# A change to a kernel

A Trainium2 kernel in raw Bass. Each change is traced through the code before it is run; then its result is given, and at the end why.

## The inputs

From the reference program:

~~~python
D_MODEL = 1024
BATCH = 1
SEQ = 512
DEPTH = 1
PLE_DIM = 256
SB_HEADS = 8
SB_HEAD_DIM = 64
SB_BLOCK = 128
RET_HEADS = 8
RET_QK_DIM = 64
RET_V_DIM = 128
RET_CHUNK = 128
ROPE_BASE = 10000.0
D_FF = 2816
CONV_WIDTH = 3
EPS = 1e-6
SB_W = SB_HEADS * SB_HEAD_DIM
RET_QK_W = RET_HEADS * RET_QK_DIM
RET_V_W = RET_HEADS * RET_V_DIM
IN_SPLITS = (SB_W, SB_W, SB_W, RET_QK_W, RET_QK_W, RET_V_W, RET_V_W, D_MODEL, D_MODEL)
D_IN = SB_W * 3 + RET_QK_W * 2 + RET_V_W * 2 + D_MODEL * 2
kernel_name = "hybrid_stickbreak_retention_convglu_ple"
_drawn_inputs = setup_inputs
def setup_inputs(seed: int = 0) -> dict:
    key = jax.random.key(seed)
    ks = jax.random.split(key, 20)
    def nrm(k, shape, fan_in):
        return jax.random.normal(k, shape, jnp.float32) * (fan_in ** -0.5)
    def gain(k, shape):
        return 1.0 + 0.1 * jax.random.normal(k, shape, jnp.float32)
    L = DEPTH
    return {
        "x": jax.random.normal(ks[0], (BATCH, SEQ, D_MODEL), jnp.float32),
        "p": jax.random.normal(ks[1], (DEPTH, BATCH, SEQ, PLE_DIM), jnp.float32),
        "g_mix": gain(ks[2], (L, D_MODEL)),
        "w_in": nrm(ks[3], (L, D_MODEL, D_IN), D_MODEL),
        "sb_q_gain": gain(ks[4], (L, SB_HEADS, SB_HEAD_DIM)),
        "sb_k_gain": gain(ks[5], (L, SB_HEADS, SB_HEAD_DIM)),
        "ret_norm_gain": gain(ks[6], (L, RET_HEADS, RET_V_DIM)),
        "w_branch_sb": nrm(ks[7], (L, SB_W, D_MODEL), SB_W),
        "w_branch_ret": nrm(ks[8], (L, RET_V_W, D_MODEL), RET_V_W),
        "w_out": nrm(ks[9], (L, D_MODEL, D_MODEL), D_MODEL),
        "g_ffn": gain(ks[10], (L, D_MODEL)),
        "w_up": nrm(ks[11], (L, D_MODEL, 2 * D_FF), D_MODEL),
        "conv_w": nrm(ks[12], (L, CONV_WIDTH, D_FF), CONV_WIDTH),
        "conv_b": 0.02 * jax.random.normal(ks[13], (L, D_FF), jnp.float32),
        "w_down": nrm(ks[14], (L, D_FF, D_MODEL), D_FF),
        "g_ple": gain(ks[15], (L, D_MODEL)),
        "w_ple_gate": nrm(ks[16], (L, D_MODEL, D_MODEL), D_MODEL),
        "w_ple_proj": nrm(ks[17], (L, PLE_DIM, D_MODEL), PLE_DIM),
    }
def setup_inputs(seed=0):
    import zlib
    import numpy as np
    out = dict(_drawn_inputs(seed))
    spreads = {}
    factors = {'sb_q_gain': 3.773, 'sb_k_gain': 3.613, 'conv_b': 6.035, 'g_ple': 3.797}
    for name, (base, spread) in spreads.items():
        noise = np.random.default_rng([zlib.crc32(name.encode()), seed]).standard_normal(out[name].shape)
        drawn = base * np.exp(spread * noise) if base else spread * noise
        out[name] = __import__('jax').numpy.asarray(drawn.astype(out[name].dtype))
    for name, factor in factors.items():
        out[name] = (out[name] * factor).astype(out[name].dtype)
    return out
~~~

## The kernel

This version passes the check below. Parts that the changes do not touch are left out, as marked.

~~~python
from contextlib import ExitStack
import concourse.bass as bass
from concourse import mybir
F32 = mybir.dt.float32
F32R = mybir.dt.float32r
I32 = mybir.dt.int32
ALU = mybir.AluOpType
ACT = mybir.ActivationFunctionType
P = 128
SEQ = 512
D = 1024
KD = D // P
NT = SEQ // P
PAIRS = 4
# ... lines 15 to 17 left out
RING = 3
SLOTS = 9
# ... lines 20 to 23 left out
GATE0 = PAIRS * SLOTS
MERGE0 = GATE0 + 6
OUT0 = MERGE0 + 4 * 6 + 2
UP0 = OUT0 + KD
# ... lines 28 to 31 left out
T_H, T_YR, T_YS = 0, 8, 16
# ... lines 33 to 49 left out
A_SG = (10, 14, 8)
# ... lines 51 to 62 left out
def build(nc, xT, pT, w_in, w_a, w_b, w_out, w_up, w_down, w_pg, w_pp, g_mix, g_ffn, g_ple, g_ret, g_sbq, g_sbk,
          conv_w, conv_b, consts, decay, rope, outT):
    with ExitStack() as ctx:
        def sb(name, shape, dt):
            return ctx.enter_context(nc.sbuf_tensor(name, shape, dt))
        def sem(name):
            return ctx.enter_context(nc.semaphore(name))
        hi = sb("hi", [P, N_TILES, SEQ], F32R)
        lo = sb("lo", [P, N_TILES, SEQ], F32R)
        fs = sb("fs", [P, N_F32, SEQ], F32)
# ... lines 73 to 87 left out
        bank = [ctx.enter_context(nc.psum_tensor(f"dense{b}", [P, SEQ], F32)) for b in range(3)]
# ... lines 89 to 92 left out
        s_whi, s_wlo, s_used = sem("s_whi"), sem("s_wlo"), sem("s_used")
# ... lines 94 to 109 left out
        s_ysum, s_yshi, s_yslo = sem("s_ysum"), sem("s_yshi"), sem("s_yslo")
# ... lines 111 to 113 left out
        s_yraw, s_ysq, s_ystat, s_yrs = sem("s_yraw"), sem("s_ysq"), sem("s_ystat"), sem("s_yrs")
        s_yqhi, s_yqlo = sem("s_yqhi"), sem("s_yqlo")
        s_silu, s_yn, s_yf, s_yrhi, s_yrlo = sem("s_silu"), sem("s_yn"), sem("s_yf"), sem("s_yrhi"), sem("s_yrlo")
        s_gate, s_sig, s_madd, s_mhi, s_mlo = sem("s_gate"), sem("s_sig"), sem("s_madd"), sem("s_mhi"), sem("s_mlo")
        s_read = sem("s_read")
        s_hsum, s_tsum, s_thi, s_tlo = sem("s_hsum"), sem("s_tsum"), sem("s_thi"), sem("s_tlo")
# ... lines 120 to 143 left out
        def read(tile):
            return tile - (OUT0 - 17)
# ... lines 146 to 182 left out
        def rv_bank(half):
            return bank[1 + half][:, :].rearrange("p (b h d) -> p h b d", b=2, h=2)
        def own(hd):
            return slice(64 * hd, 64 * hd + 64)
        def other(hd):
            return slice(64 - 64 * hd, 128 - 64 * hd)
        def by_head(hd):
            return (hi, lo)[hd]
        def sb_v(hd):
            return (hi if hd == 0 else lo)[:, T_SBV, :].rearrange("p (b t d) -> p b t d", b=NT, t=2)
        def v_turned(hd):
            return misc.rearrange("p (b h d) -> p b h d", b=NT, h=2)[:, :, hd, :]
        def quarter(t, row, col):
            return t[:, 4 * row:4 * row + 4, col * HALF:(col + 1) * HALF]
        def h_quarter(t, row, col):
            return quarter(t, row, col).rearrange("p (t u) n -> p t u n", u=2)
        def in_rows(tiles):
            return tiles.rearrange("p t (u n) -> p t u n", u=2)
# ... lines 201 to 207 stand in the diff
            return fs[:, A_SNAP, 0:HALF]
        def p5_copy():
            return fs[:, A_SNAP, HALF:SEQ]
        def region(n):
            return (z[:, 0, 0:HALF], z[:, 1, 0:HALF], aty[:, 0, 0:HALF], aty[:, 1, 0:HALF])[n - 1]
        def gate_half(m, t, half):
            return fs[:, A_SG[m % 3] + t, half * HALF:(half + 1) * HALF]
        def yq(t):
            return t[:, T_YQ:T_YQ + 2, :]
        def norm_y_pair():
            return fs[:, A_SQY:A_SQY + 5:4, :]
        block = ctx.enter_context(nc.Block())
        @block.sync
        def _(sp):
            def load(c, r, src, kt, first=False):
                if not first:
                    sp.wait_ge(s_wlo, c - 2)
                sp.dma_start(w_f[r][:, 0:kt, :], src).then_inc(s_wdma[r], 16)
# ... lines 226 to 251 left out
            def double(tile, done):
                for hd in range(2):
                    sp.dma_start(by_head(hd)[other(hd), tile, :].bitcast(F32), by_head(hd)[own(hd), tile, :].bitcast(F32)).then_inc(done, 16)
# ... lines 255 to 268 left out
            with sp.Fori(0, PAIRS - 1) as j:
# ... lines 270 to 278 left out
            for s in range(3, 7):
                pair_loads(PAIRS - 1, s)
            double_rq(PAIRS - 1)
            load(GATE0 + 3, 0, w_in[GATE0 + 3], 8)
            load(GATE0 + 4, 1, w_a[0], 4)
            load(GATE0 + 5, 2, w_b[0], 8)
            with sp.Fori(0, 2) as it:
                for mm in range(3):
                    c = MERGE0 + 12 * it + 4 * mm
                    m = 3 * it + (mm + 1)
                    load(c, (4 * mm) % RING, w_in[GATE0 + 2 + 2 * m], 8)
                    load(c + 1, (4 * mm + 1) % RING, w_in[GATE0 + 3 + 2 * m], 8)
                    load(c + 2, (4 * mm + 2) % RING, w_a[m], 4)
                    load(c + 3, (4 * mm + 3) % RING, w_b[m], 8)
            load(OUT0 - 2, 0, w_a[7], 4)
            load(OUT0 - 1, 1, w_b[7], 8)
            load(OUT0, OUT0 % RING, w_out[0], 8)
            with sp.Fori(0, 2) as it:
                for mm in range(3):
                    m = 3 * it + (mm + 1)
                    load(OUT0 + m, (OUT0 + 1 + mm) % RING, w_out[m], 8)
            load(OUT0 + 7, (OUT0 + 7) % RING, w_out[7], 8)
# ... lines 301 to 349 left out
        def _(pe):
# ... lines 351 to 355 left out
            def chunk(c, r, b, kt, tile0, hooks=None, k_first=0, last=True, before=None, halved=False, used=1):
                if halved:
                    pe.wait_ge(s_w1lo, 1)
                else:
                    pe.wait_ge(s_wlo, c + 1)
                out = bank[b][:, :]
                for k in range(kt):
                    if before and k in before:
                        pe.wait_ge(*before[k])
                    ins = split3(out, w_hi[r][:, k, :], w_lo[r][:, k, :], hi[:, tile0 + k, :],
                                 lo[:, tile0 + k, :], start=(k_first + k == 0), stop=(last and k == kt - 1))
                    if k == kt - 1:
                        ins.then_inc(s_used, used)
                    if hooks and k in hooks:
                        hooks[k]()
            def stat(w, src, done):
                return mm(misc, cst[:, w, :], fs[:, src, :], start=True, stop=True).then_inc(done, 1)
# ... lines 373 to 381 left out
            def stat_y(j):
# ... lines 383 to 387 left out
                ins.then_inc(s_ystat, 1)
# ... lines 389 to 486 left out
            def r_v(j, hooks, before):
                c = SLOTS * j + 7
                pe.wait_ge(s_wlo, c + 2)
                for step in range(2 * KD):
# ... lines 491 to 493 left out
                    for i in (2 * half, 2 * half + 1):
                        rows = slice(i * P, (i + 1) * P)
                        out = bank[1 + half][:, (i % 2) * 2 * P:(i % 2 + 1) * 2 * P]
                        w1, w0 = hi_ring[:, 1:3, k, :], lo_ring[:, 1:3, k, :]
                        ins = split3(out, hi[:, T_H + k, rows], lo[:, T_H + k, rows], w1, w0, start=(k == 0 and i % 2 == 0),
                                     stop=(k == KD - 1), skip=True)
                    if step == 2 * KD - 1:
                        ins.then_inc(s_used, 2)
# ... lines 502 to 512 left out
            def front(j, prev, first_chunk, tail=False):
# ... lines 514 to 520 left out
                for s in range(3):
                    free_bank(j, s)
                    chunk(first_chunk + s, s, s, KD, T_H, {k: places[s, k] for k in range(KD) if (s, k) in places})
            def back(j, prev):
# ... lines 525 to 541 left out
                for s in range(3, RAW_X):
# ... lines 543 to 547 left out
                    chunk(SLOTS * j + s, s % RING, s % 3, KD, T_X0 if prev is None else T_H, hooks)
# ... lines 549 to 557 left out
            chunk(0, 0, 0, KD, T_X0, before={k: (s_xlo, k + 1) for k in range(KD)})
            chunk(1, 1, 1, KD, T_X0, before={4: (s_wlo, 2)}, halved=True)
            chunk(2, 2, 2, KD, T_X0, {1: stat_x, 2: lambda: first_stat(0), 3: lambda: first_stat(1)})
            back(0, None)
            with pe.Fori(1, PAIRS) as j:
                front(j, j - 1, SLOTS * j)
                back(j, j - 1)
            last = PAIRS - 1
            front(PAIRS, last, GATE0, tail=True)
            pe.wait_ge(s_gate, 1)
            chunk(GATE0 + 3, 0, 0, KD, T_H, {5: lambda: stat_y(last)})
            def branch_a(c, r, b, **kw):
                chunk(c, r, b, 4, T_YS, **kw)
            def branch_b(c, r, b, before=None):
                chunk(c, r, b, KD, T_YR, before=before)
            def moving_h(row, col):
                return lambda t, k: quarter(t, row, col)[:, k, :]
            def moving_form(n):
                if n == 3:
                    return moving_h(0, 1)
                return lambda t, k: t[:, T_FORM[n] + k // 2, (k % 2) * HALF:(k % 2 + 1) * HALF]
            def product(out, r, k0, moving, start):
                for k in range(4):
                    ins = split3(out, w_hi[r][:, k0 + k, :], w_lo[r][:, k0 + k, :], moving(hi, k), moving(lo, k),
                                 start=(start and k == 0), stop=(k == 3), skip=True)
                ins.then_inc(s_prod, 1)
            pe.wait_ge(s_gate, 2)
            pe.wait_ge(s_yslo, PAIRS)
# ... lines 586 to 593 stand in the diff
                product(region(1), r1, 0, moving_h(0, 0), True)
                pe.wait_ge(s_form, 5 * i + 2)
                pe.wait_ge(s_tlo, 1)
                product(region(2), r2, 0, moving_form(1), True)
                pe.wait_ge(s_snap, 2 * i + 1)
                product(region(1), r1, 4, moving_h(1, 0), False)
                pe.wait_ge(s_form, 5 * i + 3)
                pe.wait_ge(s_tlo, 2)
                product(region(3), r3, 4, moving_form(2), True)
                pe.wait_ge(s_form, 5 * i + 4)
                pe.wait_ge(s_snap, 2 * i + 2)
                product(region(2), r1, 0, moving_h(1, 1), False)
                pe.wait_ge(s_wlo, c + 2)
                pe.wait_ge(s_tlo, 3)
                product(region(4), r2, 4, moving_form(4), True)
                pe.wait_ge(s_form, 5 * i + 5)
                pe.wait_ge(s_tlo, 4)
# ... lines 611 to 623 stand in the diff
                chunk(c, r, b, kt, tile0, **kw)
            def out_tile(m, b, **kw):
                tile(OUT0 + m, b, OUT0 + m, b, KD, T_M, **kw)
            out_tile(0, OUT0 % 3, before={k: (s_mlo, k + 1) for k in range(KD)})
            with pe.Fori(0, 2) as it:
                for q in range(3):
                    out_tile(3 * it + (q + 1), (OUT0 + q + 1) % 3)
            out_tile(7, (OUT0 + 7) % 3)
            def stat_res(n):
                pe.wait_ge(s_aclo, n)
                mm(misc, ones_r[:, :], hi[:, t_acc(n), :], start=True, stop=False)
                mm(misc, ones_r[:, :], lo[:, t_acc(n), :], start=False, stop=True).then_inc(s_rst, 1)
            def up(u, b, **kw):
                tile(UP0 + u, b, UP0 + u, b, KD, T_H, **kw)
            up(0, UP0 % 3, before={k: (s_relo, k + 1) for k in range(KD)})
            up(1, (UP0 + 1) % 3, hooks={1: lambda: stat_res(1)})
            with pe.Fori(0, 7) as it:
                for q in range(6):
                    up(6 * it + (q + 2), (UP0 + 2 + q) % 3)
            def down(m, b, before=None):
                pe.wait_ge(s_read, read(DOWN0 + m) - 3)
                for t in range(3):
                    k0 = sum(DOWN_K[:t])
                    chunk(DOWN0 + 3 * m + t, t, b, DOWN_K[t], T_G + k0, k_first=k0, last=(t == 2),
# ... lines 648 to 656 left out
            ple_tile(0, 0, KD, T_H, before={k: (s_relo, KD + k + 1) for k in range(KD)})
            ple_tile(1, 1, PB, T_P, hooks={0: lambda: stat_res(2)})
            for at in range(2, 2 * KD - 4):
                ple_tile(at, at, KD if at % 2 == 0 else PB, T_H if at % 2 == 0 else T_P)
            for m in (KD - 2, KD - 1):
                ple_tile(ple_place(m)[0], ple_place(m)[0], KD, T_H)
# ... lines 663 to 665 left out
            for half in range(2):
# ... lines 667 to 670 left out
                ins.then_inc(s_used, 1)
        @block.scalar
        def _(act):
            def run(out, src, func, done, **kw):
                return nc.scalar.activation(out, src, func, **kw).then_inc(done, 1)
# ... lines 676 to 680 left out
            def high(third, r, kt=8, first=False):
                act.wait_ge(s_wdma[r], 16 * (third + 1))
                if not first:
                    act.wait_ge(s_used, 3 * third + r - 2)
                nc.scalar.copy(w_hi[r][:, 0:kt, :], w_f[r][:, 0:kt, :]).then_inc(s_whi, 1)
            def raw_square(p):
# ... lines 687 to 689 left out
                run(fs[:, rows:rows + 2, :], fs[:, A_X + 2 * p:A_X + 2 * p + 2, :], ACT.Square, s_xsq)
            def first_square_of(t):
                act.wait_ge(s_used, t + 1)
                run(hi[:, T_FSQ + t, :], bank[t][:, :], ACT.Square, s_fsq)
                run(first_square(t), bank[t][:, :], ACT.Square, s_fsq)
            act.wait_ge(s_gmix, 16)
            for k in range(KD):
                if k == 0:
                    high(0, 0, first=True)
                if k % 2 == 0:
                    act.wait_ge(s_x[k // 2], 16)
                run(hi[:, T_X0 + k, :], fs[:, A_X + k, :], ACT.Identity, s_xhi, scale=gain[:, G_MIX + k, :])
            act.wait_ge(s_wdma[1], 16)
            nc.scalar.copy(w_hi[1][:, 0:4, :], w_f[1][:, 0:4, :]).then_inc(s_w1hi, 1)
            nc.scalar.copy(w_hi[1][:, 4:8, :], w_f[1][:, 4:8, :]).then_inc(s_whi, 1)
# ... lines 705 to 707 left out
            high(0, 2, first=True)
            raw_square(3)
            first_square_of(0)
            def evac(j, s):
                act.wait_ge(s_used, SLOTS * j + s + 1)
# ... lines 713 to 716 left out
                else:
                    if s == 5:
                        act.wait_ge(s_yf, j)
                    dst = fs[:, A_G + s - 5, :]
                nc.scalar.copy(dst, bank[s % 3][:, :]).then_inc(s_evac, 1)
            def square_high(j, t):
# ... lines 723 to 727 left out
                run(hi[:, T_SQ, :], fs[:, a_raw(j, t), :], ACT.Square, s_sqhi)
            def first_log(t):
                act.wait_ge(s_fvar, t + 1)
                sq = fs[:, a_sq(0, t), :]
                run(sq, sq, ACT.Ln, s_misc, scale=1.0 / 64, bias=eps_sq[:, :])
            def first_exp(t):
                sq = fs[:, a_sq(0, t), :]
                act.wait_ge(s_misc, t + 1)
                run(sq, sq, ACT.Exp, s_rs, scale=-0.5)
            def norm_qk(j, t, free):
                act.wait_ge(s_stat, 2 * j + t + 1)
                sq = fs[:, a_sq(j, t), :]
                run(sq, misc, ACT.Ln, s_misc, scale=1.0 / 64, bias=eps[:, :])
                act.wait_ge(s_misc, free)
                run(sq, sq, ACT.Exp, s_rs, scale=-0.5)
            def norm_y(j, free):
                act.wait_ge(s_ystat, j + 1)
                run(norm_y_pair(), aty[:, 1:3, :], ACT.Ln, s_misc, scale=1.0 / P, bias=eps[:, :])
                act.wait_ge(s_misc, free)
                run(norm_y_pair(), norm_y_pair(), ACT.Exp, s_yrs, scale=-0.5)
            def high_qk(j, t):
                act.wait_ge(s_nrm, 2 * j + t + 1)
                raw = a_raw(j, t)
                if isinstance(j, int):
                    ins = nc.scalar.copy(hi[:, T_SBQ + t, :], fs[:, raw, :])
                else:
                    for hd in range(2):
                        ins = nc.scalar.copy(by_head(hd)[own(hd), T_SBQ + t, :], fs[own(hd), raw, :])
                ins.then_inc(s_nhi, 1)
            def high_rot(j, t):
                act.wait_ge(s_fac, 2 * j + t + 1)
                raw = A_RAW + (3 + t) % 2
                for hd in range(2):
                    ins = nc.scalar.copy(by_head(hd)[own(hd), T_RQ + t, :], fs[own(hd), raw, :])
                ins.then_inc(s_rhi, 1)
            def zero_half(tile):
                act.wait_ge(s_used, RAW_X)
                for hd in range(2):
                    run(by_head(hd)[other(hd), tile, :], fs[other(hd), A_COS, :], ACT.Identity, s_zero, scale=0.0)
            def high_v(j):
                act.wait_ge(s_vt, j + 1)
                for hd in range(2):
                    ins = nc.scalar.copy(sb_v(hd)[:, :, 0, :], v_turned(hd))
                ins.then_inc(s_vhi, 1)
            def high_rv(j, half):
                act.wait_ge(s_used, SLOTS * j + 9)
                nc.scalar.copy(rv_rows(hi, half), rv_bank(half)).then_inc(s_vhi, 1)
            def high_y(j):
                act.wait_ge(s_yf, j + 1)
                nc.scalar.copy(hi[:, bass.ds(T_YR + 2 * j, 2), :], fs[:, A_Y:A_Y + 2, :]).then_inc(s_yrhi, 1)
            def r_high(j, g):
# ... lines 779 to 783 left out
                nc.scalar.copy(r_pair(hi, g), z[:, :, 0:r_width(g)]).then_inc(s_rahi, 1)
            def y_raw(j):
                act.wait_ge(s_vr, 3 * j + 3)
                nc.scalar.copy(fs[:, A_Y:A_Y + 2, :], aty[:, 1:3, :]).then_inc(s_yraw, 1)
            def y_square(j):
                act.wait_ge(s_yraw, j + 1)
                run(norm_y_pair(), fs[:, A_Y:A_Y + 2, :], ACT.Square, s_ysq)
            def y_square_high(j):
                act.wait_ge(s_ysq, j + 1)
                nc.scalar.copy(yq(hi), norm_y_pair()).then_inc(s_yqhi, 1)
            def sigmoid_tables():
                nc.scalar.preload_act_table_set("sigmoid_and_others")
            def silu(j):
                act.wait_ge(s_evac, EVACS * j + 7)
                g = fs[:, A_G:A_G + 2, :]
                run(g, g, ACT.Silu, s_silu)
                ln_exp_tables()
            def y_out(j, hd):
                act.wait_ge(s_ysum, 2 * j + hd + 1)
                nc.scalar.copy(fs[:, A_YE + hd, :], ybank).then_inc(s_ysraw, 1)
# ... lines 804 to 807 left out
            def y_high(j):
                act.wait_ge(s_ysadd, 2 * j + 2)
                nc.scalar.copy(hi[:, T_YS + j, :], fs[:, A_YE, :]).then_inc(s_yshi, 1)
            def sb_factors(j, g):
# ... lines 812 to 817 left out
                run(fs[:, A_AT:A_AT + 2, 0:group_width(g)], zz, ACT.Sigmoid, s_beta)
                act.wait_ge(s_beta, 3 * j + g + 1)
                run(zz, zz, ACT.Sigmoid, s_f, scale=-1.0)
            def sb_high(j, g):
                act.wait_ge(s_tr, 3 * j + g + 1)
                first = 0
                for to in turned_to(g):
                    n = len(range(10)[to]) * P
                    ins = nc.scalar.copy(at_blocks(hi)[:, :, to, :],
# ... lines 827 to 829 left out
            def ahead(j, s):
                q = s + 2
                high(3 * j + q // 3, q % 3)
            def start():
# ... lines 834 to 836 left out
                run(fs[:, A_G + 1, :], misc, ACT.Identity, s_xvar, scale=EPS * 64 / D)
                act.wait_ge(s_fsqlo, 1)
                run(fs[:, A_RS, :], misc, ACT.Ln, s_xln, scale=1.0 / D, bias=eps[:, :])
# ... lines 840 to 842 left out
                run(fs[:, A_RS, :], fs[:, A_RS, :], ACT.Exp, s_xrs, scale=-0.5)
# ... lines 844 to 849 left out
            def high_h(k):
                act.wait_ge(s_hf, H_ORDER.index(k) + 1)
                nc.scalar.activation(hi[:, T_H + k, :], fs[:, A_X + k, :], ACT.Identity,
# ... lines 853 to 934 left out
            with act.Fori(1, PAIRS) as j:
                front(j, j - 1)
                back(j, j - 1)
            last = PAIRS - 1
            def raw_gate(n):
                act.wait_ge(s_used, GATE0 + n + 1)
                nc.scalar.copy(fs[:, A_SG[n // 2] + n % 2, :], bank[n % 3][:, :]).then_inc(s_gate, 1)
            high_rv(last, 0)
            ahead(last, 8)
            high_rv(last, 1)
            y_move(last, 1)
            r_high(last, 0)
            ahead(PAIRS, 0)
            r_high(last, 1)
            raw_gate(0)
            ahead(PAIRS, 1)
            r_high(last, 2)
            raw_gate(1)
            high((GATE0 + 4) // 3, 1, 4)
# ... lines 954 to 963 stand in the diff
            high((GATE0 + 5) // 3, 2)
# ... lines 965 to 977 stand in the diff
            def high_weight_form(i, n, count, r, k0):
                act.wait_ge(s_ssum, 4 * i + count)
                nc.scalar.copy(w_hi[r][:, k0:k0 + 4, :], weight_form(n)).then_inc(s_shi, 1)
            def high_last_quarter(c):
                r = c % RING
                act.wait_ge(s_wdma[r], 16 * (c // RING + 1))
                act.wait_ge(s_used, c - 1)
                nc.scalar.copy(w_hi[r][:, 4:8, :], w_f[r][:, 4:8, :]).then_inc(s_whi, 1)
            def high_behind(c, product, kt):
                act.wait_ge(s_wdma[c % RING], 16 * (c // RING + 1))
# ... lines 988 to 1002 stand in the diff
                act.wait_ge(s_prod, 7 * i + 1)
                if i:
                    act.wait_ge(s_comb, 5 * i)
                else:
                    act.wait_ge(s_tlo, 1)
                nc.scalar.copy(p1_copy(), region(1)).then_inc(s_snap, 1)
                high_weight_form(i, 4, 4, r1, 0)
                high((c + 2) // RING, r3, 4)
                high_merged(m - 1, (m - 1) % 3)
                act.wait_ge(s_prod, 7 * i + 2)
                nc.scalar.copy(p5_copy(), region(2)).then_inc(s_snap, 1)
                high_weight_form(i, 3, 2, r2, 0)
                act.wait_ge(s_prod, 7 * i + 3)
                act.wait_ge(s_tlo, 2)
                nc.scalar.activation(gate_half(m + 1, 0, 0), region(1), ACT.Sigmoid)
                high_behind(c + 3, 7 * i + 5, 8)
                act.wait_ge(s_comb, 5 * i + 2)
                run(gate_half(m + 1, 0, 1), gate_half(m + 1, 0, 1), ACT.Sigmoid, s_gate)
                high_behind(c + 4, 7 * i + 7, 8 if m < KD - 2 else 4)
                act.wait_ge(s_comb, 5 * i + 5)
# ... lines 1023 to 1029 stand in the diff
            high(OUT0 // 3, OUT0 % 3)
            high_merged(6, 0)
            high((OUT0 + 1) // 3, (OUT0 + 1) % 3)
            high((OUT0 + 2) // 3, (OUT0 + 2) % 3)
            high_merged(7, 1)
            def residual(t, n, col):
                act.wait_ge(s_read, read(t))
                x = fs[:, A_X + n, :]
                run(hi[:, T_H + n, :], x, ACT.Identity, s_rehi, scale=gain[:, col + n, :])
                run(fs[:, A_SQR, :], x, ACT.Square, s_rsq)
            def high_acc(n):
                act.wait_ge(s_acc, KD * n)
                nc.scalar.copy(hi[:, t_acc(n), :], fs[:, A_ACC, :]).then_inc(s_achi, 1)
                ln_exp_tables()
            def norm_res(n):
                act.wait_ge(s_rst, n)
                run(fs[:, A_RS, :], misc, ACT.Ln, s_rln, scale=1.0 / D, bias=eps[:, :])
                act.wait_ge(s_rln, n)
                run(fs[:, A_RS, :], fs[:, A_RS, :], ACT.Exp, s_rrs, scale=-0.5)
            high((OUT0 + 3) // 3, (OUT0 + 3) % 3)
            residual(OUT0, 0, G_FFN)
            with act.Fori(0, 2) as it:
                for q in range(3):
                    c = OUT0 + 4 + q
                    high(c // 3 + it, c % 3)
                    n = 3 * it + (q + 1)
                    residual(OUT0 + n, n, G_FFN)
            def conv_gelu(f):
                act.wait_ge(s_read, read(UP0 + 2 * f))
                run(fs[:, A_C, :], fs_flat[:, A_CONV * SEQ + 2:A_CONV * SEQ + 2 + SEQ], ACT.Identity, s_c0,
                    scale=cw[:, 2, f, :], bias=cw[:, 3, f, :])
                act.wait_ge(s_c2, f + 1)
                run(fs[:, A_C, :], fs[:, A_C, :], ACT.Gelu_apprx_tanh, s_gelu)
            def high_g(f):
                act.wait_ge(s_g, f + 1)
                nc.scalar.copy(hi[:, T_G + f, :], fs[:, A_U, :]).then_inc(s_ghi, 1)
            residual(OUT0 + 7, 7, G_FFN)
            high((UP0 + 2) // 3, (UP0 + 2) % 3)
            high_acc(1)
            high((UP0 + 3) // 3, (UP0 + 3) % 3)
# ... lines 1070 to 1074 left out
            with act.Fori(0, 7) as it:
                for q in range(3):
                    c = UP0 + 4 + 2 * q
                    f = 3 * it + (q + 1)
                    high(c // 3 + 2 * it, c % 3)
                    high_g(f - 1)
                    high((c + 1) // 3 + 2 * it, (c + 1) % 3)
                    conv_gelu(f)
            def down_ahead(m, t):
                u = t + 2
                high(DOWN0 // 3 + m + u // 3, u % 3, DOWN_K[u % 3])
# ... lines 1086 to 1089 left out
            nc.scalar.copy(hi[:, T_P:T_P + PB, :], fs[:, A_P:A_P + PB, :]).then_inc(s_phi, 1)
# ... lines 1091 to 1095 left out
            with act.Fori(0, 2) as it:
                for q in range(3):
# ... lines 1098 to 1100 left out
                    high(DOWN0 // 3 + n + 2, 0, 8)
                    high(DOWN0 // 3 + n + 2, 1, 8)
            def ple_ahead(at):
                high((PLE0 + at) // 3, at % 3, PB if at in (ple_place(m)[1] for m in range(KD)) else 8)
            def ple_gate(m):
                act.wait_ge(s_read, read(PLET0 + ple_place(m)[0]))
                run(ple_gate_row(m), ple_gate_row(m), ACT.Sigmoid, s_pg)
# ... lines 1108 to 1119 left out
        def _(dve):
            def tt(out, a, b, op, done):
                return nc.vector.tensor_tensor(out, a, b, op).then_inc(done, 1)
            def stt(out, a, scalar, b, op0, op1, done):
                return nc.vector.scalar_tensor_tensor(out=out, in0=a, scalar=scalar, in1=b, op0=op0,
                                                      op1=op1).then_inc(done, 1)
            def low(third, r, kt=8):
                dve.wait_ge(s_whi, 3 * third + r + 1)
                tt(w_lo[r][:, 0:kt, :], w_f[r][:, 0:kt, :], w_hi[r][:, 0:kt, :], ALU.subtract, s_wlo)
# ... lines 1129 to 1146 left out
            low(0, 0)
# ... lines 1148 to 1162 left out
            low(0, 2)
# ... lines 1164 to 1171 left out
            low(1, 0)
            first_square_low(1)
            def scaled_gain():
                dve.wait_ge(s_gain, 16 * 5)
                g8 = gain[:, G_SBQ:G_SBQ + PAIRS, 0]
# ... lines 1177 to 1180 left out
            def low_h(k):
                dve.wait_ge(s_hhi, H_ORDER.index(k) + 1)
                stt(lo[:, T_H + k, :], fs[:, A_X + k, :], gain[:, G_MIX + k, :], hi[:, T_H + k, :], ALU.mult,
                    ALU.subtract, s_h)
            def evac_x(s):
                dve.wait_ge(s_used, s + 1)
# ... lines 1187 to 1195 left out
                nc.vector.tensor_tensor(fs[:, dst, :], bank[s % 3][:, :], fs[:, A_RS, :],
# ... lines 1197 to 1211 left out
            def first_norm(t):
                dve.wait_ge(s_rs, t + 1)
                stt(fs[:, a_raw(0, t), :], bank[t][:, :], gain[:, (G_SBQ, G_SBK)[t], :], fs[:, a_sq(0, t), :],
# ... lines 1215 to 1253 left out
            def low_rot(j, t):
                dve.wait_ge(s_rhi, 2 * j + t + 1)
                if t == 0 and isinstance(j, int):
                    dve.wait_ge(s_used, RAW_X)
# ... lines 1258 to 1284 left out
            def y_swish(j):
# ... lines 1286 to 1288 left out
                tt(y, y, fs[:, A_G:A_G + 2, :], ALU.mult, s_yf)
# ... lines 1290 to 1293 left out
            def sb_weights(j, g):
# ... lines 1295 to 1297 left out
                if g == 0 and not isinstance(j, int):
                    dve.wait_ge(s_yslo, j)
# ... lines 1300 to 1328 left out
            def y_low(j):
                dve.wait_ge(s_yshi, j + 1)
                tt(lo[:, T_YS + j, :], fs[:, A_YE, :], hi[:, T_YS + j, :], ALU.subtract, s_yslo)
            def ahead(j, s):
                q = s + 2
                low(3 * j + q // 3, q % 3)
# ... lines 1335 to 1431 left out
            with dve.Fori(1, PAIRS) as j:
                front(j, j - 1)
                back(j, j - 1)
            last = PAIRS - 1
            low_rv(last, 0)
            r_masked(last, 0)
            ahead(last, 8)
            r_low(last, 0)
            low_rv(last, 1)
            ahead(PAIRS, 0)
            r_masked(last, 1)
            r_low(last, 1)
            ahead(PAIRS, 1)
            r_masked(last, 2)
            r_low(last, 2)
            y_add(last)
            low((GATE0 + 4) // 3, 1, 4)
            def whole(rows, row, col):
                tt(rows, h_quarter(hi, row, col), h_quarter(lo, row, col), ALU.add, s_hsum)
            def form_sum(n, a, b, h_done, t_done):
                dve.wait_ge(s_hsum, h_done)
                if t_done:
                    dve.wait_ge(s_tsum, t_done)
                tt(form_raw(n), a, b, ALU.subtract, s_tsum)
# ... lines 1456 to 1472 stand in the diff
                r = c % RING
                dve.wait_ge(s_whi, c + 1)
                tt(w_lo[r][:, :, :], w_f[r][:, :, :], w_hi[r][:, :, :], ALU.subtract, s_form)
            def weight_sums(i, c):
                r1, r2 = c % RING, (c + 1) % RING
                a11, a12 = w_f[r1][:, 0:4, :], w_f[r1][:, 4:8, :]
                a21, a22 = w_f[r2][:, 0:4, :], w_f[r2][:, 4:8, :]
                dve.wait_ge(s_wdma[r2], 16 * ((c + 1) // RING + 1))
                if i:
                    dve.wait_ge(s_form, 5 * i)
                tt(weight_form(1), a21, a22, ALU.add, s_ssum)
                tt(weight_form(3), a11, a21, ALU.subtract, s_ssum)
                dve.wait_ge(s_ssum, 4 * i + 1)
                tt(weight_form(2), weight_form(1), a11, ALU.subtract, s_ssum)
                dve.wait_ge(s_ssum, 4 * i + 3)
                tt(weight_form(4), a12, weight_form(2), ALU.subtract, s_ssum)
            def low_weight_form(i, n, count, r, k0):
                dve.wait_ge(s_shi, 4 * i + count)
                tt(w_lo[r][:, k0:k0 + 4, :], weight_form(n), w_hi[r][:, k0:k0 + 4, :], ALU.subtract, s_form)
            def low_last_quarter(c):
                r = c % RING
# ... lines 1494 to 1509 stand in the diff
                tt(g, bank[b][:, :], g, ALU.mult, s_read)
            def merge(m, ring):
                g0, g1 = fs[:, A_SG[ring], :], fs[:, A_SG[ring] + 1, :]
                dve.wait_ge(s_read, 2 * m + 2)
                tt(g0, g0, g1, ALU.add, s_madd)
# ... lines 1515 to 1533 stand in the diff
                tt(gate_half(m + 1, 0, 1), region(3), p1_copy(), ALU.add, s_comb)
                dve.wait_ge(s_prod, 7 * i + 5)
                dve.wait_ge(s_comb, 5 * i + 1)
                tt(gate_half(m + 1, 0, 1), region(2), gate_half(m + 1, 0, 1), ALU.add, s_comb)
                low((c + 3) // RING, r1)
                dve.wait_ge(s_prod, 7 * i + 7)
                tt(gate_half(m + 1, 1, 0), region(3), p1_copy(), ALU.add, s_comb)
                dve.wait_ge(s_snap, 2 * i + 2)
                dve.wait_ge(s_comb, 5 * i + 3)
                tt(gate_half(m + 1, 1, 1), gate_half(m + 1, 1, 0), p5_copy(), ALU.add, s_comb)
                dve.wait_ge(s_comb, 5 * i + 4)
# ... lines 1545 to 1563 stand in the diff
            dve.wait_ge(s_gate, 16)
            branch(7, 0, OUT0 - 1, 0, 1)
            branch(7, 1, OUT0, 1, 1)
            merge(7, 1)
            low((OUT0 + 2) // 3, (OUT0 + 2) % 3)
            low_merged(7, 1)
            def residual(n, phase, col, used, b):
                x = fs[:, A_X + n, :]
                dve.wait_ge(s_used, used)
                tt(x, x, bank[b][:, :], ALU.add, s_read)
                at = KD * phase + n + 1
                dve.wait_ge(s_rehi, at)
                stt(lo[:, T_H + n, :], x, gain[:, col + n, :], hi[:, T_H + n, :], ALU.mult, ALU.subtract,
                    s_relo)
                dve.wait_ge(s_rsq, at)
                acc, sq = fs[:, A_ACC, :], fs[:, A_SQR, :]
                if isinstance(n, int) and n == 0:
                    nc.vector.tensor_copy(acc, sq).then_inc(s_acc, 1)
                else:
# ... lines 1583 to 1587 left out
            low((OUT0 + 3) // 3, (OUT0 + 3) % 3)
            dve.wait_ge(s_xt, 16)
            residual(0, 0, G_FFN, OUT0 + 1, OUT0 % 3)
            with dve.Fori(0, 2) as it:
                for q in range(3):
                    c = OUT0 + 4 + q
                    low(c // 3 + it, c % 3)
                    n = 3 * it + (q + 1)
                    residual(n, 0, G_FFN, OUT0 + n + 1, (OUT0 + q + 1) % 3)
            a_pad = fs_flat[:, A_CONV * SEQ:A_CONV * SEQ + SEQ + 2]
            cv, rs = fs[:, A_C, :], fs[:, A_RS, :]
            def gate_path(f, b):
                dve.wait_ge(s_used, UP0 + 2 * f + 1)
                tt(a_pad[:, 2:], bank[b][:, :], rs, ALU.mult, s_read)
# ... lines 1602 to 1605 left out
            def value_path(f, b):
                u = fs[:, A_U, :]
                dve.wait_ge(s_used, UP0 + 2 * f + 2)
                tt(u, bank[b][:, :], rs, ALU.mult, s_read)
                dve.wait_ge(s_gelu, f + 1)
                dve.wait_ge(s_read, read(UP0 + 1 + 2 * f))
# ... lines 1612 to 1614 left out
            residual(7, 0, G_FFN, OUT0 + 8, (OUT0 + 7) % 3)
            low((UP0 + 2) // 3, (UP0 + 2) % 3)
# ... lines 1617 to 1619 left out
            low((UP0 + 3) // 3, (UP0 + 3) % 3)
            dve.wait_ge(s_rrs, 1)
            gate_path(0, UP0 % 3)
            with dve.Fori(0, 7) as it:
                for q in range(3):
                    c = UP0 + 4 + 2 * q
                    f = 3 * it + (q + 1)
                    low(c // 3 + 2 * it, c % 3)
                    value_path(f - 1, (UP0 + 1 + 2 * q) % 3)
                    low((c + 1) // 3 + 2 * it, (c + 1) % 3)
                    gate_path(f, (UP0 + 2 + 2 * q) % 3)
            def down_ahead(m, t):
                u = t + 2
                low(DOWN0 // 3 + m + u // 3, u % 3, DOWN_K[u % 3])
# ... lines 1634 to 1643 left out
            with dve.Fori(0, 2) as it:
                for q in range(3):
# ... lines 1646 to 1648 left out
                    low(DOWN0 // 3 + n + 2, 0, 8)
                    low(DOWN0 // 3 + n + 2, 1, 8)
            def ple_ahead(at):
                low((PLE0 + at) // 3, at % 3, PB if at in (ple_place(m)[1] for m in range(KD)) else 8)
            def ple_gate(m):
                at = ple_place(m)[0]
                dve.wait_ge(s_used, PLE0 + at + 1)
                if 1 <= m < KD - 1:
                    dve.wait_ge(s_y, m)
                tt(ple_gate_row(m), bank[(PLET0 + at) % 3][:, :], rs, ALU.mult, s_read)
            def ple_out(m):
# ... lines 1660 to 1662 left out
                dve.wait_ge(s_used, PLE0 + at + 1)
                tt(t, bank[(PLET0 + at) % 3][:, :], t, ALU.mult, s_read)
                dve.wait_ge(s_read, read(PLET0 + at))
                tt(x, x, t, ALU.add, s_y)
            def ple_last():
                m, at = KD - 1, ple_place(KD - 1)[1]
                dve.wait_ge(s_pg, KD)
                for half in range(2):
                    cols = slice(half * SEQ // 2, (half + 1) * SEQ // 2)
                    x, t = fs[:, A_X + m, cols], ple_gate_row(m)[:, cols]
                    dve.wait_ge(s_used, PLE0 + at + 1 + half)
                    tt(t, aty[:, 1 + half, 0:SEQ // 2], t, ALU.mult, s_read)
                    dve.wait_ge(s_read, read(PLET0 + at) + half)
# ... lines 1676 to 1693 left out
def _constants(np):
# ... lines 1695 to 1702 left out
    heads = np.arange(2 * PAIRS)
# ... lines 1704 to 1706 left out
    decay = decay.reshape(PAIRS, 2, P, SEQ).transpose(0, 2, 1, 3).astype(np.float32)
# ... lines 1708 to 1713 left out
def kernel(**inputs):
    import numpy as np
    import concourse.bacc as bacc
    from concourse.bass_utils import run_bass_kernel_spmd as run
# ... lines 1718 to 1720 left out
    for j in range(PAIRS):
# ... lines 1722 to 1729 left out
    laid = {
# ... lines 1731 to 1736 left out
        "g_ret": cols(a["ret_norm_gain"], 8), "g_sbq": cols(a["sb_q_gain"], PAIRS),
        "g_sbk": cols(a["sb_k_gain"], PAIRS),
# ... lines 1739 to 1749 left out
    got = run(nc, [arrays], core_ids=[0]).results[0]["out_t"]
    return np.ascontiguousarray(np.asarray(got).reshape(D, SEQ).T[None])
~~~

## The check

Each version is built for the chip and then run in the instruction-level simulator with its race detector on. The run must end, and the outputs must be finite and agree with the reference within bounds. A version can fail by a data race, a semaphore race, a deadlock, NaN or inf, wrong values, a read of memory that it has not written, or a refusal by the build. The simulator fills memory that was never written with NaN and refuses most reads of bytes that still belong to an earlier tile.

## Change 1, to the kernel above

~~~diff
--- before.py
+++ after.py
@@ -201,7 +201,7 @@
         def form(t, n):
             return h_quarter(t, 0, 1) if n == 3 else in_rows(t[:, T_FORM[n]:T_FORM[n] + 2, :])
         def form_raw(n):
-            return in_rows({1: fs[:, 2:5:2, :], 2: fs[:, 8:10, :], 3: fs[:, 0:2, :], 4: fs[:, 16:18, :]}[n])
+            return in_rows({1: fs[:, 2:5:2, :], 2: fs[:, 12:14, :], 3: fs[:, 0:2, :], 4: fs[:, 16:18, :]}[n])
         def weight_form(n):
             return fs[:, A_S[n - 1], :].rearrange("p (k n) -> p k n", k=4)
         def p1_copy():
@@ -586,8 +586,16 @@
             branch_a(GATE0 + 4, 1, 1)
             pe.wait_ge(s_gate, 3)
             branch_b(GATE0 + 5, 2, 2, before={6: (s_yrlo, PAIRS)})
-            for m in range(1, KD - 1):
-                i, c = m - 1, MERGE0 + 4 * (m - 1)
+            pe.wait_ge(s_gate, 4)
+            chunk(MERGE0, 0, 0, KD, T_H)
+            pe.wait_ge(s_read, 1)
+            chunk(MERGE0 + 1, 1, 1, KD, T_H)
+            pe.wait_ge(s_read, 2)
+            branch_a(MERGE0 + 2, 2, 2)
+            pe.wait_ge(s_gate, 5)
+            branch_b(MERGE0 + 3, 0, 0)
+            for m in range(2, KD - 1):
+                i, c = m - 2, MERGE0 + 4 * (m - 1)
                 r1, r2, r3 = c % RING, (c + 1) % RING, (c + 2) % RING
                 pe.wait_ge(s_gate, 2 * m + 2)
                 pe.wait_ge(s_form, 5 * i + 1)
@@ -611,13 +619,12 @@
                 pe.wait_ge(s_comb, 5 * i + 1)
                 product(region(3), r2, 0, moving_form(3), False)
                 pe.wait_ge(s_read, 2 * m - 1)
-                branch_a(c + 2, r3, 0, used=3)
+                branch_a(c + 2, r3, 1, used=3)
                 pe.wait_ge(s_read, 2 * m)
-                branch_b(c + 3, r1, 1)
+                branch_b(c + 3, r1, 2)
             pe.wait_ge(s_gate, 16)
+            branch_a(OUT0 - 2, 0, 0)
             pe.wait_ge(s_read, 13)
-            branch_a(OUT0 - 2, 0, 0)
-            pe.wait_ge(s_read, 14)
             branch_b(OUT0 - 1, 1, 1)
             def tile(t, b, c, r, kt, tile0, **kw):
                 pe.wait_ge(s_read, read(t) - 3)
@@ -954,10 +961,6 @@
             y_raw(last)
             y_square(last)
             y_square_high(last)
-            def high_form(n, done):
-                act.wait_ge(s_tsum, done)
-                nc.scalar.copy(form(hi, n), form_raw(n)).then_inc(s_thi, 1)
-            high_form(1, 1)
             act.wait_ge(s_ysadd, 2 * PAIRS)
             raw_gate(2)
             y_high(last)
@@ -965,13 +968,17 @@
             norm_y(last, 3 * PAIRS)
             raw_gate(3)
             high(MERGE0 // 3, 0)
+            def high_form(n, done):
+                act.wait_ge(s_tsum, done)
+                nc.scalar.copy(form(hi, n), form_raw(n)).then_inc(s_thi, 1)
+            act.wait_ge(s_ystat, PAIRS)
+            high_form(1, 1)
             high_y(last)
-            act.wait_ge(s_ystat, PAIRS)
-            high_form(2, 3)
             for m in range(2):
                 act.wait_ge(s_gate, 2 * m + 2)
                 g = fs[:, A_SG[m]:A_SG[m] + 2, :]
                 run(g, g, ACT.Sigmoid, s_sig)
+            high(MERGE0 // 3, 1)
             def high_merged(m, ring):
                 act.wait_ge(s_madd, m + 1)
                 nc.scalar.copy(hi[:, T_M + m, :], fs[:, A_SG[ring], :]).then_inc(s_mhi, 1)
@@ -988,15 +995,24 @@
                 act.wait_ge(s_prod, product)
                 nc.scalar.copy(w_hi[c % RING][:, 0:kt, :], w_f[c % RING][:, 0:kt, :]).then_inc(s_whi, 1)
             def first_forms(i, c):
-                act.wait_ge(s_used, c)
+                act.wait_ge(s_used, c - 1)
                 high_weight_form(i, 1, 1, (c + 1) % RING, 0)
                 high_last_quarter(c + 1)
-            first_forms(0, MERGE0)
+            def plain_gate(t):
+                act.wait_ge(s_used, MERGE0 + t + 1)
+                run(fs[:, A_SG[2] + t, :], bank[t][:, :], ACT.Sigmoid, s_gate)
+            high(MERGE0 // 3, 2, 4)
+            high_form(2, 3)
+            high_merged(0, 0)
+            high(MERGE0 // 3 + 1, 0)
+            plain_gate(0)
             high_form(4, 4)
-            act.wait_ge(s_used, GATE0 + 4)
+            high(MERGE0 // 3 + 1, 1)
+            plain_gate(1)
             high_form(3, 2)
-            for m in range(1, KD - 1):
-                i, c = m - 1, MERGE0 + 4 * (m - 1)
+            first_forms(0, MERGE0 + 4)
+            for m in range(2, KD - 1):
+                i, c = m - 2, MERGE0 + 4 * (m - 1)
                 r1, r2, r3 = c % RING, (c + 1) % RING, (c + 2) % RING
                 act.wait_ge(s_used, c)
                 high_weight_form(i, 2, 3, r3, 4)
@@ -1023,7 +1039,7 @@
                 g = fs[:, A_SG[(m + 1) % 3] + 1, :]
                 run(g, g, ACT.Sigmoid, s_gate)
                 if m < KD - 2:
-                    first_forms(m, c + 4)
+                    first_forms(m - 1, c + 4)
                 else:
                     high((OUT0 - 1) // RING, (OUT0 - 1) % RING)
             act.dma_start(fs[:, A_X:A_X + 8, :], xT).then_inc(s_xt, 16)
@@ -1456,17 +1472,16 @@
             def low_form(n, done):
                 dve.wait_ge(s_thi, done)
                 tt(form(lo, n), form_raw(n), form(hi, n), ALU.subtract, s_tlo)
+            h11 = in_rows(fs[:, 8:10, :])
             dve.wait_ge(s_fac, 2 * PAIRS)
             whole(form_raw(1), 0, 0)
             whole(form_raw(3), 0, 1)
             form_sum(1, form_raw(3), form_raw(1), 2, 0)
             y_square_low(last)
-            low_form(1, 1)
             low((GATE0 + 5) // 3, 2)
-            whole(form_raw(2), 1, 1)
             y_low(last)
-            form_sum(3, form_raw(2), form_raw(3), 3, 0)
-            form_sum(2, form_raw(2), form_raw(1), 3, 2)
+            whole(h11, 1, 1)
+            form_sum(3, h11, form_raw(3), 3, 0)
             y_norm(last)
             y_swish(last)
             def low_first_weights(c):
@@ -1494,16 +1509,11 @@
                 dve.wait_ge(s_whi, c + 1)
                 nc.vector.tensor_tensor(w_lo[r][:, 4:8, :], w_f[r][:, 4:8, :], w_hi[r][:, 4:8, :],
                                         ALU.subtract).then_inc(s_wlo, 2)
-            low_first_weights(MERGE0)
+            low(MERGE0 // 3, 0)
             low_y(last)
-            dve.wait_ge(s_yslo, PAIRS)
-            whole(form_raw(4), 1, 0)
-            form_sum(4, form_raw(4), form_raw(2), 4, 3)
-            weight_sums(0, MERGE0)
-            low_weight_form(0, 1, 1, (MERGE0 + 1) % RING, 0)
-            low_last_quarter(MERGE0 + 1)
-            low_form(2, 2)
-            low_form(4, 3)
+            low_form(1, 1)
+            dve.wait_ge(s_yf, 2 * PAIRS)
+            form_sum(2, h11, form_raw(1), 3, 2)
             def branch(m, t, used, b, ring):
                 g = fs[:, A_SG[ring] + t, :]
                 dve.wait_ge(s_used, used)
@@ -1515,19 +1525,35 @@
             def low_merged(m, ring):
                 dve.wait_ge(s_mhi, m + 1)
                 tt(lo[:, T_M + m, :], fs[:, A_SG[ring], :], hi[:, T_M + m, :], ALU.subtract, s_mlo)
+            low(MERGE0 // 3, 1)
+            dve.wait_ge(s_sig, 1)
+            branch(0, 0, GATE0 + 5, 1, 0)
+            low(MERGE0 // 3, 2, 4)
+            branch(0, 1, MERGE0, 2, 0)
+            merge(0, 0)
+            low_form(2, 2)
+            low_merged(0, 0)
+            low(MERGE0 // 3 + 1, 0)
+            whole(form_raw(4), 1, 0)
+            form_sum(4, form_raw(4), form_raw(2), 4, 3)
+            dve.wait_ge(s_tlo, 2)
+            weight_sums(0, MERGE0 + 4)
+            low_first_weights(MERGE0 + 4)
+            low_form(4, 3)
             dve.wait_ge(s_sig, 2)
-            branch(0, 0, GATE0 + 5, 1, 0)
-            for m in range(1, KD - 1):
-                i, c = m - 1, MERGE0 + 4 * (m - 1)
+            branch(1, 0, MERGE0 + 3, 2, 1)
+            low_form(3, 4)
+            low_weight_form(0, 1, 1, (MERGE0 + 5) % RING, 0)
+            low_last_quarter(MERGE0 + 5)
+            for m in range(2, KD - 1):
+                i, c = m - 2, MERGE0 + 4 * (m - 1)
                 r1, r2, r3 = c % RING, (c + 1) % RING, (c + 2) % RING
                 low_weight_form(i, 2, 2, r3, 4)
-                if i == 0:
-                    low_form(3, 4)
-                branch(m - 1, 1, c, 2 if m == 1 else 1, (m - 1) % 3)
+                branch(m - 1, 1, c, 0 if m == 2 else 2, (m - 1) % 3)
                 merge(m - 1, (m - 1) % 3)
+                low_weight_form(i, 4, 3, r1, 0)
                 low((c + 2) // RING, r3, 4)
                 low_merged(m - 1, (m - 1) % 3)
-                low_weight_form(i, 4, 3, r1, 0)
                 low_weight_form(i, 3, 4, r2, 0)
                 dve.wait_ge(s_prod, 7 * i + 4)
                 dve.wait_ge(s_snap, 2 * i + 1)
@@ -1545,19 +1571,18 @@
                 tt(gate_half(m + 1, 1, 0), region(4), gate_half(m + 1, 1, 0), ALU.add, s_comb)
                 if m < KD - 2:
                     low_first_weights(c + 4)
-                    weight_sums(m, c + 4)
+                    weight_sums(m - 1, c + 4)
                 else:
                     low((c + 4) // RING, r2, 4)
-                if m > 1:
-                    dve.wait_ge(s_gate, 2 * m + 2)
-                branch(m, 0, c + 3, 0, m % 3)
+                dve.wait_ge(s_gate, 2 * m + 2)
+                branch(m, 0, c + 3, 1, m % 3)
                 if m < KD - 2:
-                    low_weight_form(m, 1, 1, r3, 0)
+                    low_weight_form(m - 1, 1, 1, r3, 0)
                     low_last_quarter(c + 5)
                 else:
                     low((c + 5) // RING, r3)
             low(OUT0 // 3, OUT0 % 3)
-            branch(6, 1, OUT0 - 2, 1, 0)
+            branch(6, 1, OUT0 - 2, 2, 0)
             merge(6, 0)
             low((OUT0 + 1) // 3, (OUT0 + 1) % 3)
             low_merged(6, 0)
~~~

### Trace

1. The diff, hunk by hunk.
 - `form_raw(2)` moves from fs rows 8:10 to 12:14.
 - PE: m=1 becomes four plain chunks, MERGE0..MERGE0+3, in banks 0, 1, 2, 0. The product loop starts at m=2 with `i = m - 2`.
 - PE loop: `branch_a` moves to bank 1 and `branch_b` to bank 2. `branch_a(OUT0 - 2, 0, 0)` moves ahead of the `s_read` 13 wait, and the wait for 14 goes.
 - ACT: `high_form(1, 1)` comes later. Plain `high` calls and `plain_gate` (banks 0, 1 into rows 8, 9, `s_gate`) are added. `first_forms` waits one `s_used` less.
 - DVE: `h11` in rows 8:10, plain `low` calls, a new wait `s_yf >= 2 * PAIRS`, loss of `s_yslo >= PAIRS`, form 4 before `low`, new bank numbers.

2. Constants. GATE0 = 36, MERGE0 = 36+6 = 42, OUT0 = 42+24+2 = 68, RING = 3, PAIRS = 4. `A_SG` gives rows 10/11, 14/15 and 8/9.

3. Are the banks of the plain part free when written? Bank 0 held gate 3, which `raw_gate(3)` reads, raising `s_gate` to 4. Chunk 42 waits for that. Bank 1 held chunk 40, which `branch(0, 0, GATE0 + 5, 1, 0)` reads (`s_used` 41), and chunk 43 waits for `s_read` 1. Bank 2 held chunk 41, whose reader is `branch(0, 1, MERGE0, 2, 0)`, and chunk 44 waits for `s_read` 2. Chunk 45 reuses bank 0 after `s_gate` 5 from `plain_gate(0)`. All four are ordered.

4. Banks in the loop. At m=2, c=46: PE first waits for `s_gate` 6, so `plain_gate(1)` has left bank 1. `branch_a` writes bank 1, and `branch_b` writes bank 2 after `s_read` 4, while bank 2's reader `branch(1, 0, MERGE0 + 3, 2, 1)` is read 3. DVE reads chunk 45 through `0 if m == 2 else 2`, which is bank 0. At m=3, `s_read` 5 is `branch(2, 0, ..., 1, ...)` and 6 is `branch(2, 1, ...)` on bank 2. At m=6 the waits are 11 and 12, with the same pattern.

5. The tail. `branch_a(OUT0 - 2, 0, 0)` needs bank 0, last read by `branch(1, 1)` at `s_read` 4, long passed. `branch_b(OUT0 - 1, 1, 1)` waits for 13, which is `branch(6, 0)` on bank 1. `out_tile(0)` uses bank 68 % 3 = 2 and waits for `read(OUT0) - 3` = 14, the read of bank 2 by `branch(6, 1, OUT0 - 2, 2, 0)`. So dropping the explicit 14 is covered.

6. Weight counters. Plain `low` calls take `s_wlo` to 43, 44, 45, 46; `low_last_quarter(47)` adds 2, giving 48 = c+2 at c=46. `high(15, 1)` is chunk 46 and gives `s_whi` 47, the value `low_first_weights(46)` needs. `first_forms(0, 46)` waits for `s_used` 45: slot 2 was last read by chunk 44, whose end is 45. In the loop, `first_forms(m - 1, c + 4)` waits for c+3, the end of `branch_a(c + 2)` on the same slot. These counts agree.

7. `s_form` order. First weights 5i+1, form 1 5i+2, form 2 5i+3, form 4 5i+4, form 3 5i+5. Moving form 4 ahead of `low((c + 2) // RING, r3, 4)` keeps this order. ACT issues form 4 before `high((c + 2) // RING, r3, 4)` too, so no cycle arises there.

8. Gate indices. Chunks 42 and 43 carry `w_in[GATE0 + 4]` and `[GATE0 + 5]`, the gates of m=2, and `plain_gate` puts them in `A_SG[2]`. `s_gate` stands at 6 before m=2 and gains 2 per trip for five trips, ending at 16 as `dve.wait_ge(s_gate, 16)` wants.

9. `h11` against `plain_gate`. Does ACT overwrite rows 8:10 while DVE still reads them? The last reader is `form_sum(2, h11, form_raw(1), 3, 2)`, raising `s_tsum` to 3. ACT runs `high_form(2, 3)`, which waits for 3, before `plain_gate(0)`. That closes the overwrite, provided `form_sum(2)` is reached.

10. Is it reached? The new line just before it is `dve.wait_ge(s_yf, 2 * PAIRS)`, a wait for 8. The printed increment of `s_yf` is the single one ending `y_swish`: `tt(y, y, fs[:, A_G:A_G + 2, :], ALU.mult, s_yf)`, covering both heads' rows at once. The three body lines before it are left out, so the step size needs support from the printed readers.

11. Reader one: `high_y(j)` waits for `s_yf` at `j + 1` and then reads both A_Y rows, with j=3 giving 4. Reader two: `evac` at s == 5 does `act.wait_ge(s_yf, j)` before overwriting A_G, which `y_swish(j-1)` reads. With one increment per pair, j is exactly the completion of pair j-1. With two per pair, pair 3 would stand at 8 and both waits would pass while `y_swish` was still to run, so rows would be read or overwritten unordered. That is incompatible with the passing version. The step is therefore one per pair, and the final value is 4.

12. Could a later increment supply the rest? `y_swish(last)` is already issued above the new wait in DVE's stream. Nothing printed after it touches `s_yf`, and later phases of DVE stand behind the wait in the same stream. The factor 2 suits `s_fac` or `s_ysadd`, which count 2 per pair (`2 * j + t + 1`, `2 * j + 2`), not this one.

13. What precedes the hang? DVE's `low(MERGE0 // 3, 0)` needs `s_whi` 43, from ACT's `high(MERGE0 // 3, 0)`. `low_y(last)` follows `high_y`, and `high_y` needs only `s_yf` 4. `low_form(1, 1)` needs `s_thi` 1 from `high_form(1, 1)`, which needs `s_tsum` 1. All of them can be met, so DVE arrives at the new wait and stops.

14. The consequences. ACT passes the sigmoids and `high(MERGE0 // 3, 1)`, and `high(MERGE0 // 3, 2, 4)` needs `s_used` 42, which PE can give. It then stops in `high_form(2, 3)` at `s_tsum` 3. PE stops on chunk 42 or on `s_read` 1, since `branch(0, 0)` stands behind DVE's wait. SP stops on `s_wlo`. The output is never written.

15. Other places before the stop. `whole(h11, 1, 1)` writes rows 8:10, as the old form 2 sum did, now after `y_low`, not before it. Rows 12:14 are first written only after the blocked wait, so their other owners, left out of the print, cannot matter. The removed `s_yslo >= PAIRS` guarded `whole(form_raw(4), 1, 0)`, which also stands behind the stop.

16. Weighing. The bank, ring and gate counts all close. The wait for 8 on a semaphore that ends at 4 is certain on every schedule and is met before any doubtful overlap in the new placement. The forecast is a hang on DVE at the `s_yf` wait.

Verdict before the run: it deadlocks (chance of passing: 4 in 100).

### Result

The version deadlocked.

~~~text
DeadlockException: Deadlock detected!
simulate(): machine quiescent with 7 timeline(s) still parked — deadlock:
  The program has branches, so an instruction said to be still to come may never run.
  Core 0: DVE is stuck at I-5311 (EventSemaphore, just before kernel.py:1138): s_yf (Sem174) is 4 and must be >= 8. Everything found on this core that adds to it has run; DVE I-5302 (TensorTensor, kernel.py:1138) is the last in program order.
  Core 0: SP is stuck at I-6238 (FusedRegOps, just before kernel.py:225): s_wlo (Sem104) is 43 and must be >= 44. DVE I-5314 (TensorTensor, kernel.py:1138) would add 1, but comes 2 instructions after I-5311, where DVE is stuck; 63 more instructions would add to it.
  Core 0: PE is stuck at I-1741 (EventSemaphore, just before kernel.py:353): s_read (Sem182) is 0 and must be >= 1. DVE I-5317 (TensorTensor, kernel.py:1138) would add 1, but comes 4 instructions after I-5311, where DVE is stuck; 50 more instructions would add to it.
  Core 0: PL is stuck at I-6216 (EventSemaphore, just after kernel.py:348): barrier_Pool_Activation_PE_DVE_SP_gather (Sem96) is 0 and must be >= 4. SP I-6213 (Drain, just after kernel.py:335) would add 1, but comes 105 instructions after I-6238, where SP is stuck; 3 more instructions would add to it.
  Core 0: ACT is stuck at I-4101 (TensorCopy, kernel.py:973): s_tsum (Sem184) is 2 and must be >= 3. DVE I-5312 (TensorTensor, kernel.py:1138) would add 1, but comes 1 instruction after I-5311, where DVE is stuck; 1 more instruction would add to it.
~~~

## Trying a fix

Steps 10 to 12 found this fault. The message's first stuck line has DVE at I-5311, where s_yf is 4 and must be >= 8. That is `dve.wait_ge(s_yf, 2 * PAIRS)`. The repair must keep the order after the last `y_swish` while counting one per pair, so the bound is PAIRS.

~~~diff
--- before.py
+++ after.py
@@ -1513,5 +1513,5 @@
             low_y(last)
             low_form(1, 1)
-            dve.wait_ge(s_yf, 2 * PAIRS)
+            dve.wait_ge(s_yf, PAIRS)
             form_sum(2, h11, form_raw(1), 3, 2)
             def branch(m, t, used, b, ring):
~~~

The last y_swish raises s_yf to 4, so DVE reaches form_sum(2), s_tsum 3 and the first branch, which release ACT, PE and SP. The later bank, s_wlo, s_form and s_gate counts close. What remains is the new placement: rows 12:14 may be shared with left-out owners such as the weight forms, and the wait for s_tlo 2 does not cover the read by form_sum(4). That overlap is the main doubt. Chance of passing: 77 in 100.

The patched version failed with a data race.

~~~text
RaceCondition: Single-core race (core 0)
WRITE(fs) without proper synchronization with prior op READ(fs) which is DVE instruction #318, but this WRITE is only synchronized with DVE instructions through #317.
Prior Instruction I-5333 : DVE TensorTensor wait:S[s_tsum]>=3 out=[dt.float32@fs_set+8192:[[9216, 128], [1, 1024]]] in=[dt.float32@fs_set+8192:[[9216, 128], [1, 1024]], dt.float32@fs_set+6144:[[9216, 128], [1, 1024]]] op=AluOpType.subtract  update:S[s_tsum]++1
Current Instruction I-5336 : DVE TensorTensor wait:S[s_wdma2]>=256 out=[dt.float32@fs_set+6144:[[9216, 128], [1, 512]]] in=[dt.float32@w_f2_set:[[1024, 128], [1, 512]], dt.float32@w_f2_set+512:[[1024, 128], [1, 512]]] op=AluOpType.add  update:S[s_ssum]++1
~~~

### A second try, on top of the first

The first fault is gone and another that it hid now shows: DVE passed the s_yf wait. I-5333 is `form_sum(4, form_raw(4), form_raw(2), 4, 3)`. Its second input starts at 6144, which is row 12 of 512 elements, the new place of `form_raw(2)`, and it raises s_tsum to 4. I-5336 is the first add of `weight_sums(0, MERGE0 + 4)`, `weight_form(1)`, and it writes row 12. The wait between them, `dve.wait_ge(s_tlo, 2)`, covers DVE's work only up to `low_form(2, 2)`, issued before `form_sum(4)`. At rows 8:10 the form did not meet the weight forms; the move to 12:14 set this off. A repair that keeps these rows must order the write after that last read. Waiting for s_tsum 4 before `weight_sums` does so and keeps the rows.

~~~diff
--- before.py
+++ after.py
@@ -1538,4 +1538,5 @@
             form_sum(4, form_raw(4), form_raw(2), 4, 3)
             dve.wait_ge(s_tlo, 2)
+            dve.wait_ge(s_tsum, 4)
             weight_sums(0, MERGE0 + 4)
             low_first_weights(MERGE0 + 4)
~~~

form_sum(4) stands above the new wait in the same stream, and its needs, s_hsum 4 and s_tsum 3, come from earlier DVE work, so no cycle arises. The write of row 12 then follows every read of form_raw(2). The other weight forms come after the same wait. A later overlap in left-out rows or tiles could still show, but the printed bank, ring and gate orders close. Chance of passing: 83 in 100.

The patched version passed the check.

The run confirms both waits together in the simulator, and the version was not run on a chip. The patch cures both faults and keeps all of the change.

## Why change 1 failed

The deciding rule, from the code and the message, is that a wait above the highest count that a semaphore reaches never passes. A chip would hang too; the Trainium skill's page "Debugging Trainium Hangs" names unsatisfiable semaphore waits as a cause of hangs.

The rule of the second fault, from the detector's message, is that issue order on DVE does not by itself order a write by one tensor instruction after an earlier one's read. A wait that counts that reader or a later compute instruction of the engine, directly or through another engine that waited for it, orders it, and so does an explicit drain. Before the change `form_raw(2)` lay in rows 8:10, and the same pair, `form_sum(4)` followed by `weight_sums`, passed with no such wait.

The trace in hindsight. Steps 10 to 12 decided it: one increment per pair, a final value of 4, and no later adder. One number in step 11 does not fit: with two per pair, "pair 3 would stand at 8" while `y_swish` was still to run. Before the last `y_swish` only three pairs have counted, so it would be 6, which already passes a wait for 4; the conclusion stands. Step 7 listed no order between `form_sum(4)` and `weight_sums`. Step 15 held for the version as run, because the stop came first, but the owners of rows 12:14 mattered once the stop was gone. The run of the first patch showed the race there, and the second patched version passed with the wait for `s_tsum` 4.

To carry over. When a change adds a wait on an existing semaphore, count, from the incrementing line, the increments that can run without the new wait having passed, and compare with the other waits on that semaphore. A factor such as two per pair belongs only where the semaphore rises by two for each pair, as the waits `2 * j + t + 1` on `s_fac` show. When a change moves a buffer to other rows, list every read of it and check that the next write of those rows is ordered after each of them.
